# A change to a kernel

A Trainium2 kernel in raw Bass. Each change is traced through the code before it is run; then its result is given, and at the end why.

## The inputs

From the reference program:

~~~python
D_MODEL = 1024
BATCH = 1
SEQ = 512
DEPTH = 1
DEC_BATCH = 1
DEC_SEQ = 1024
PAST_LEN = 128
GRID_W = 64
HEAD_DIM = 64
N_Q_HEADS = 8
N_KV_HEADS = 2
Q_PER_KV = N_Q_HEADS // N_KV_HEADS
ATTN_WIDTH = N_Q_HEADS * HEAD_DIM
KV_WIDTH = N_KV_HEADS * HEAD_DIM
POOL_WINDOWS = (2, 4, 8, 16)
N_POOL_GROUPS = len(POOL_WINDOWS)
POOL_WIDTH = D_MODEL - ATTN_WIDTH
POOL_GROUP_DIM = POOL_WIDTH // N_POOL_GROUPS
MIX_WIDTH = ATTN_WIDTH + POOL_WIDTH
IN_WIDTH = ATTN_WIDTH + 2 * KV_WIDTH + POOL_WIDTH
D_FF = 4 * D_MODEL
Q_BLOCK = 128
ROPE_THETA = 10000.0
EPS = 1e-6
kernel_name = "hymba_attn_pool_encoder"
_drawn_inputs = setup_inputs
def setup_inputs(seed: int = 0) -> dict:
    key = jax.random.key(seed)
    ks = jax.random.split(key, 13)
    f32 = jnp.float32
    def nrm(k, shape, scale):
        return jax.random.normal(k, shape, f32) * scale
    return {
        "x_prompt": nrm(ks[0], (BATCH, SEQ, D_MODEL), 1.0),
        "x_sample": nrm(ks[1], (DEC_BATCH, DEC_SEQ, D_MODEL), 1.0),
        "norm1_g": 1.0 + nrm(ks[2], (DEPTH, D_MODEL), 0.05),
        "w_in": nrm(ks[3], (DEPTH, D_MODEL, IN_WIDTH), D_MODEL ** -0.5),
        "q_norm_g": 1.0 + nrm(ks[4], (DEPTH, HEAD_DIM), 0.05),
        "k_norm_g": 1.0 + nrm(ks[5], (DEPTH, HEAD_DIM), 0.05),
        "w_pool": nrm(ks[6], (DEPTH, N_POOL_GROUPS, POOL_GROUP_DIM, POOL_GROUP_DIM), POOL_GROUP_DIM ** -0.5),
        "pool_scale": 1.0 + nrm(ks[7], (DEPTH, POOL_WIDTH), 0.1),
        "w_out": nrm(ks[8], (DEPTH, MIX_WIDTH, D_MODEL), MIX_WIDTH ** -0.5),
        "norm2_g": 1.0 + nrm(ks[9], (DEPTH, D_MODEL), 0.05),
        "w_up": nrm(ks[10], (DEPTH, D_MODEL, D_FF), D_MODEL ** -0.5),
        "w_down": nrm(ks[11], (DEPTH, D_FF, D_MODEL), D_FF ** -0.5),
    }
def setup_inputs(seed=0):
    import zlib
    import numpy as np
    out = dict(_drawn_inputs(seed))
    spreads = {}
    factors = {'q_norm_g': 8.0, 'k_norm_g': 8.0}
    for name, (base, spread) in spreads.items():
        noise = np.random.default_rng([zlib.crc32(name.encode()), seed]).standard_normal(out[name].shape)
        drawn = base * np.exp(spread * noise) if base else spread * noise
        out[name] = __import__('jax').numpy.asarray(drawn.astype(out[name].dtype))
    for name, factor in factors.items():
        out[name] = (out[name] * factor).astype(out[name].dtype)
    return out
~~~

## The kernel

This version passes the check below. Parts that the changes do not touch are left out, as marked.

~~~python
from contextlib import ExitStack
import numpy as np
import concourse.bass as bass
from concourse import mybir
ALU = mybir.AluOpType
ACT = mybir.ActivationFunctionType
AX = mybir.AxisListType
F32 = mybir.dt.float32
F32R = mybir.dt.float32r
P = 128
D = 1024
KT = D // P
HEAD = 64
NQ, NKV = 8, 2
NQK = NQ + NKV
ATT = NQ * HEAD
QKW = NQK * HEAD
QKVW = ATT + 2 * NKV * HEAD
GROUPS = 4
WINDOWS = (2, 4, 8, 16)
INW = QKVW + GROUPS * P
SEQ_P, SEQ_S = 512, 1024
T = SEQ_P + SEQ_S
TT = T // P
NB = T // 512
FF = 4 * D
FC = P
NCH = FF // FC
STEPS_F = NCH // 2
PAD = 8
WINDOW_STEPS = 2 * sum(g + 2 for g in range(GROUPS))
EPS = 1e-6
SCALE = HEAD ** -0.5
THETA = 10000.0
GRID_W = 64
SEQS = ((0, SEQ_P), (SEQ_P, SEQ_S))
UP0 = (0, SEQ_P + 2 * PAD)
UPW = T + 4 * PAD
def hybrid_layer(nc, x, g1, w_in, gqk, w_pool, pool_scale, w_out, g2, w_up, w_down,
                 ident_d, rope_d, edge_d, y):
    with ExitStack() as ctx:
        def sem(name):
            return ctx.enter_context(nc.semaphore(name))
        def at(name, off, shape, dt=F32):
            return nc.alloc_sbuf_tensor_at(name, [P] + shape, dt, offset=BASE + off)
        BASE = 640
# ... lines 47 to 61 left out
        M = 1536
        X = M
# ... lines 64 to 73 left out
        R = X + 24576 + 4 * GROUPS * UPW
        QT = at("QT", R, [5, T])
        wraw = at("wraw", R, [KT, INW])
        V = at("V", R + 30720, [TT, NKV, 2 * HEAD], F32R)
        S = R + 43008
# ... lines 79 to 82 left out
        W = S + 114688
# ... lines 84 to 87 left out
        KA = [at("KA0", X + 20480, [NKV, SEQ_P], F32R), at("KA1", S + 6144, [NKV, SEQ_S], F32R)]
        KB = [at("KB0", W, [NKV, SEQ_P], F32R), at("KB1", S + 14336, [NKV, SEQ_S], F32R)]
# ... lines 90 to 108 left out
        C = R2 + 65536
# ... lines 110 to 115 left out
        SLOTS = 7
# ... lines 117 to 129 left out
        HID = (A11, A12, S2, S3, S1, A22, S4)
        ps = ctx.enter_context(nc.psum_tensor("ps", [P, 8, 512], F32))
# ... lines 132 to 216 left out
        h2_lo = sem("h2_lo")
# ... lines 218 to 221 left out
        wu_lo = sem("wu_lo")
# ... lines 223 to 225 left out
        up_done = sem("up_done")
        relu_done = sem("relu_done")
# ... lines 228 to 230 left out
        hid_lo = sem("hid_lo")
# ... lines 232 to 234 left out
        FIRST = 1
        block = ctx.enter_context(nc.Block())
        STEPS, GRP = 8, 4
        class Seq:
            def __init__(self, n):
                self.n = n
                self.start, self.len = SEQS[n]
                self.per = 1 if n == 0 else 4
                self.tiles = 1024 // self.len
                self.halves = 2 if n == 0 else 1
                self.kts = self.len // P
            def job(self, pair, idx):
                return NQ // 2 * self.n + pair * self.per + idx
            def turn(self, pair, idx, k):
                return self.job(pair, idx) * STEPS + k
            def group(self, pair, idx, u):
                return self.job(pair, idx) * GRP + u
            def out(self, pair, idx, half):
                return NQ * self.n + pair * self.per * self.halves + idx + half * (self.n == 0)
            def parity(self, pair, idx):
                return (idx if self.n else pair) % 2
            def half_of(self, idx, k):
                return idx % 2 if self.n else k // self.kts
        seqs = [Seq(0), Seq(1)]
        OUTS = NQ + 2 * NQ
        JOBS = seqs[1].job(NQ // 2, 0)
        GROUPS_ALL = seqs[1].group(NQ // 2, 0, 0)
        def pair_kv(pair):
            return pair // (NQ // 2 // NKV)
        def later_job(s, pair, idx, ahead):
            pair, idx = pair + (idx + ahead) // s.per, (idx + ahead) % s.per
            if isinstance(pair, int) and pair >= NQ // 2:
                if s.n == 1:
                    return None
                over = (pair - NQ // 2) * s.per + idx
                return seqs[1], over // seqs[1].per, over % seqs[1].per
            return s, pair, idx
        def scored_in(s, pair, idx, k):
            if k % 2 == 0:
                return None
            later = later_job(s, pair, idx, 1 if k == 1 else 2)
            return later and (*later, (k // 2 + 3) % GRP)
        def transposed_in(s, pair, idx, k):
            if k + 2 < STEPS:
                return s, pair, idx, k + 2
            later = later_job(s, pair, idx, 1)
            return later and (*later, k + 2 - STEPS)
        def exped_in(s, pair, idx, k):
            if k % 2 == 0:
                return None
            later = later_job(s, pair, idx, 1 if k < 4 else 2)
            return later and (*later, (k // 2 + 2) % GRP)
        def inverted_in(s, pair, idx, k):
            if k % 2:
                return None
            if k:
                return exped_in(s, pair, idx, k - 1)
            later = later_job(s, pair, idx, 1)
            return later and (*later, 1)
        def q_split_in(s, pair, idx, k):
            later = later_job(s, pair, idx, 3)
            if not later:
                return None
            if later[0].n:
                return (*later, 0) if k == 4 else None
            return (*later, (k - 4) // 2) if k in (4, 6) else None
        def z_saver(m):
            return (z_act, m // 3 + 1) if m % 3 == 0 else (z_dve, m - m // 3)
        def unit_columns(m):
            g, b = m // NB, m % NB
            s = min(b, 1)
            return g, b, pool_pos(s) + b * 512 - SEQS[s][0]
        def pool_pos(s):
            return UP0[s] + PAD
        OPENS = (0, 1, 3)
        GATHER = (0, 1, 0, 2, 0, 2, 0)
        QUARTERS = ((0, 0), (0, 0), (1, 0), (1, 1), (1, 1), (1, 0), (0, 1))
        def gather_banks(b, o):
            k = (b + GATHER[o]) % 3 * 2
            return ps[:, k:k + 2]
        def acc_quarter(b, half, h):
            t = 4 * b + 2 * half
            return yacc[:, t:t + 2, h * 512:(h + 1) * 512]
        def y_quarter(b, half, h):
            t = 4 * b + 2 * half
            return y[t * P:(t + 2) * P, h * 512:(h + 1) * 512].rearrange("(q p) n -> p q n", p=P)
        @block.sync
        def _(sp):
            def load_x(t, i):
                sp.wait_ge(xs_done, t - 1)
                sp.dma_start(xin[:, i], x[bass.ds(t * P, P)]).then_inc(x_in[i], 16)
# ... lines 326 to 344 left out
            def load_rope(t, i):
                sp.wait_ge(cos_done, FIRST + t - 1)
                sp.wait_ge(sin_done, FIRST + t - 1)
                sp.dma_start(rope[:, i], rope_d[bass.ds(t, 1)].rearrange("a p c h -> (a p) c h")
                             ).then_inc(rope_in[i], 16)
# ... lines 350 to 355 left out
            def double_k(seg, kv):
                a, b = kv * 64, (1 - kv) * 64
                for ready, kx in ((k_hi, KA[seg]), (k_lo, KB[seg])):
                    sp.wait_ge(ready, seg * NKV + kv + 1)
                    sp.dma_start(kx[b:b + 64, kv].bitcast(F32), kx[a:a + 64, kv].bitcast(F32)
                                 ).then_inc(k_dup[seg], 16)
# ... lines 362 to 369 left out
            def move_out(s, pair, idx, half):
                n = s.out(pair, idx, half)
                a, b = half * 64, (1 - half) * 64
                sp.wait_ge(o_copied, n + 1)
                sp.dma_start(o_part[a:a + 64], o_full[b:b + 64, half]).then_inc(o_moved[half], 16)
# ... lines 375 to 406 left out
            def reload(b):
                sp.dma_start(yacc[:, 4 * b:4 * b + 4],
                             y[b * 512:(b + 1) * 512].rearrange("(t p) n -> p t n", p=P)).then_inc(y_in[b], 16)
            def load_wd(n):
                for f in range(2):
                    sp.wait_ge(wu_lo, 2 * n + f + 1)
                    sp.dma_start(wdraw[f][:], w_down[bass.ds((2 * n + f) * P, P)].rearrange("p (h n) -> p h n", h=2)
                                 ).then_inc(wd_in[f], 16)
            def load_wu(n):
                for f in range(2):
                    sp.wait_ge(wd_lo, SLOTS * (n - 1) + 5 + 2 * f)
                    sp.dma_start(wuraw[f][:], w_up[bass.ds(2 * n + f, 1)].rearrange("a p k f -> (a p) k f")
                                 ).then_inc(wu_in[f], 16)
# ... lines 420 to 432 left out
            for b in range(NB):
                for half, h in ((0, 0), (1, 1), (1, 0), (0, 1)):
                    last = max(o for o in range(SLOTS) if QUARTERS[o] == (half, h))
                    sp.wait_ge(acc_done, SLOTS * (NB * (STEPS_F - 1) + b + 1) + last + 1)
                    sp.dma_start(y_quarter(b, half, h), acc_quarter(b, half, h)).then_inc(y_out, 16)
            sp.wait_ge(y_out, 16 * 4 * NB)
        @block.tensor
        def _(pe):
# ... lines 441 to 443 left out
            def three(out, w_hi, w_lo, m_hi, m_lo, start, stop, resumed=False):
                pe.matmul(out, w_hi, m_hi, start=start, stop=False, skip_group_check=resumed)
                pe.matmul(out, w_hi, m_lo, start=False, stop=False, skip_group_check=resumed)
                return pe.matmul(out, w_lo, m_hi, start=False, stop=stop, skip_group_check=resumed)
            def transpose_x(t):
                pe.wait_ge(xs_done, t + 1)
                pe.wait_ge(hT_lo, t)
                for k in range(KT):
                    mm = pe.transpose(psw[:, k * P:(k + 1) * P], xs[:, k * P:(k + 1) * P], ident[:])
                mm.then_inc(xT_done, 1)
            def project_qkv(t, i):
                buf, tok = i // 2, (i % 2) * P
                pe.wait_ge(hT_lo, t + 1)
                pe.wait_ge(qk_copied, FIRST + t)
                for out, c0, c1 in ((ps[:, 2, :], 0, 512), (ps[:, 3, 0:QKVW - 512], 512, QKVW)):
                    if c0:
                        pe.wait_ge(v_lo, FIRST + t)
                    for k in range(KT):
                        if i == 0 and c0 == 0:
                            pe.wait_ge(wi_lo, k + 1)
                        mm = three(out, hThi[buf][:, k, tok:tok + P], hTlo[buf][:, k, tok:tok + P],
                                   wihi[:, k, c0:c1], wilo[:, k, c0:c1], k == 0, k == KT - 1)
                mm.then_inc(qkv_done, 1)
            def project_u(p, buf, between):
                pe.wait_ge(u_saved, FIRST + p)
                pe.wait_ge(wi_u_lo, KT)
                for g in range(GROUPS):
                    between(g)
                    c0 = QKVW + g * P
                    for k in range(KT):
                        mm = three(ps[:, 4 + g // 2, (g % 2) * 256:(g % 2) * 256 + 256],
                                   wihi[:, k, c0:c0 + P], wilo[:, k, c0:c0 + P],
                                   hThi[buf][:, k, :], hTlo[buf][:, k, :], k == 0, k == KT - 1)
                mm.then_inc(u_done, 1)
            def transpose_qk(t, i):
                pe.wait_ge(rope_done, FIRST + t + 1)
                pe.wait_ge(qkT_saved, FIRST + t)
                for j in range(5):
                    mm = pe.transpose(psw[:, 3072 + j * P:3072 + (j + 1) * P],
                                      roped[:, i % 2, 2 * j:2 * j + 2].rearrange("p h d -> p (h d)"), ident[:])
                mm.then_inc(qkT_done, 1)
            def project_block(n, last):
                for i in range(4):
# ... lines 487 to 491 left out
                        def between(g):
                            if g == 2:
                                transpose_qk(t - 1, i - 1)
                            if last and i == 3:
                                first_scores(g)
                        project_u(n * 2 + i // 2, i // 2, between)
                        transpose_qk(t, i)
            def scores(s, pair, idx, u):
# ... lines 500 to 507 left out
                for h in range(2):
# ... lines 509 to 514 left out
                    mm = pe.matmul(out, q, KB[s.n][:, bass.ds(kv, 1), key0:key0 + 512].rearrange("p a c -> p (a c)"),
                                   start=False, stop=True)
                mm.then_inc(s_done, 1)
            def transpose_p(s, pair, idx, k):
                half = s.half_of(idx, k) if s.n == 0 else 0
                if k % s.kts == 0:
                    pe.wait_ge(norm_done, s.group(pair, idx, (half + 1) * GRP // s.halves))
                if k < 2 and not (s.n == 0 and pair == 0):
                    pe.wait_ge(pT_lo, s.turn(pair, idx, k) - 1)
                for qt in range(4):
                    u, c0 = (qt, 0) if s.n else (2 * half + qt // 2, (qt % 2) * 512)
                    c0 += (k % s.kts) * P
                    mm = pe.transpose(ps[:, 4 + k % 3, qt * P:(qt + 1) * P],
                                      prob[s.parity(pair, idx)][:, u, c0:c0 + P], ident[:])
                mm.then_inc(pT_done, 1)
            def values(s, pair, idx, k):
                kt = k % s.kts
# ... lines 532 to 542 left out
            def map_pool(m):
                if m == 0:
                    pe.wait_ge(wp_lo, 1)
                    pe.wait_ge(exp_done, GROUPS_ALL)
                g, b, _ = unit_columns(m)
                pe.wait_ge(d_lo, m + 1)
                if m >= 4:
                    pe.wait_ge(*z_saver(m - 4))
                three(ps[:, m % 4], wphi[:, g], wplo[:, g], dhi[:, m % 4], dlo[:, m % 4],
                      True, True).then_inc(z_done, 1)
            def attend(s, pair, last=False):
                for idx in range(s.per):
                    for k in range(STEPS):
# ... lines 556 to 560 left out
                        if scored_in(s, pair, idx, k):
                            scores(*scored_in(s, pair, idx, k))
                        if not ends:
                            values(s, pair, idx, k)
                        if last and idx == 3:
# ... lines 566 to 568 left out
            def first_scores(u):
                if u == 0:
                    pe.wait_ge(hT_lo, TT)
                if u == 1:
                    pe.wait_ge(qk_copied, FIRST + TT)
                    pe.wait_ge(v_lo, FIRST + TT)
                scores(seqs[0], 0, 0, u)
# ... lines 576 to 595 left out
            def project_out(t, i):
                pe.wait_ge(c_lo, t + 1)
                if not isinstance(t, int) or t >= 2:
                    pe.wait_ge(x2_done, FIRST + t - 1)
                for k in range(KT):
                    if isinstance(t, int) and t == 0:
                        pe.wait_ge(wo_hi, k + 1)
                    for c in (chi, clo):
                        for h in range(2):
                            pe.matmul(ps[:, 2 * i + h], c[:, i, k], wohi[:, k, h * 512:(h + 1) * 512],
                                      start=(k == 0 and c is chi), stop=False)
                for k in range(KT):
                    if isinstance(t, int) and t == 0:
                        pe.wait_ge(wo_lo, k + 1)
                    for h in range(2):
                        mm = pe.matmul(ps[:, 2 * i + h], chi[:, i, k], wolo[:, k, h * 512:(h + 1) * 512],
                                       start=False, stop=(k == KT - 1))
                mm.then_inc(out_done, 1)
            def transpose_x2(t):
                pe.wait_ge(xs2_done, FIRST + t + 1)
                pe.wait_ge(h2_lo, FIRST + t)
                for k in range(KT):
                    mm = pe.transpose(psw[:, 2048 + k * P:2048 + (k + 1) * P], xs2[:, k * P:(k + 1) * P], ident[:])
                mm.then_inc(xT2_done, 1)
            project_out(0, 0)
            with pe.Fori(0, TT // 2 - 1) as h2:
                t = h2 * 2 + 1
                for i in range(2):
                    project_out(t + i, (1 + i) % 2)
                    transpose_x2(t + i - 1)
            project_out(TT - 1, 1)
            transpose_x2(TT - 2)
            def up_block(c, b, f):
                m = c * NB + b
                if isinstance(c, int) and c == 0:
                    pe.wait_ge(h2_lo, FIRST + 4 * (b + 1))
                if b == 0:
                    pe.wait_ge(wu_lo, 2 * c + f + 1)
                if not (isinstance(m, int) and m == 0):
                    pe.wait_ge(relu_done, 2 * m + f - 1)
                for k in range(KT):
                    mm = three(ps[:, 6 + f], wuhi[f][:, k], wulo[f][:, k],
                               h2hi[:, k, b * 512:(b + 1) * 512], h2lo[:, k, b * 512:(b + 1) * 512],
                               k == 0, k == KT - 1)
                mm.then_inc(up_done, 1)
            def down_product(c, b, o):
                m = c * NB + b
                if b == 0:
                    pe.wait_ge(wd_lo, SLOTS * c + o + 1)
                if o == 0:
                    pe.wait_ge(hid_lo, 2 * m + 1)
                if o == 2:
                    pe.wait_ge(hid_lo, 2 * m + 2)
                pe.wait_ge(acc_done, SLOTS * m + (2, 6, SLOTS + 1, SLOTS, SLOTS + 3, SLOTS + 4, SLOTS + 5)[o])
                banks = gather_banks(b, o)
                for j in range(2):
                    tok = slice(j * P, (j + 1) * P)
                    mm = three(banks[:, j], hidhi[:, HID[o], tok], hidlo[:, HID[o], tok], wdhi[o][:], wdlo[o][:],
                               o in OPENS, True, o not in OPENS)
                mm.then_inc(down_done, 1)
            def mlp_chunk(c, last=False):
                for b in range(NB):
                    nxt = (c, b + 1) if b + 1 < NB else None if last else (c + 1, 0)
                    if nxt:
                        up_block(*nxt, 0)
                    for o in range(3):
                        down_product(c, b, o)
                    if nxt:
                        up_block(*nxt, 1)
                    for o in range(3, SLOTS):
                        down_product(c, b, o)
            up_block(0, 0, 0)
            transpose_x2(TT - 1)
            up_block(0, 0, 1)
            mlp_chunk(0)
            with pe.Fori(1, STEPS_F - 1) as c:
                mlp_chunk(c)
            mlp_chunk(STEPS_F - 1, True)
        @block.scalar
        def _(act):
            for count in (qk_copied, u_saved, qkT_saved):
                act.sem_inc(count, FIRST)
            def copy(out, in_, **kw):
                return act.activation(out, in_, ACT.Copy, **kw)
            def square_x(t, i):
                act.wait_ge(x_in[i], 16 * (t // 2) + 16)
                act.wait_ge(msx_done, t)
                act.wait_ge(ssx_done, t)
                act.activation(junk[:], xin[:, i], ACT.Square, scale=D ** -0.5, accum_out=ssx[:]).then_inc(ssx_done, 1)
            def split_hT(t, i):
                act.wait_ge(xT_done, t + 1)
                copy(hThi[i // 2][:, :, (i % 2) * P:(i % 2) * P + P],
                     psw[:, 0:D].rearrange("p (k c) -> p k c", k=KT)).then_inc(hT_hi, 1)
            def split_wi(k):
                act.wait_ge(w_in_in[k], 16)
                copy(wihi[:, k, 0:QKVW], wraw[:, k, 0:QKVW]).then_inc(wi_hi, 1)
            def split_wi_u(k):
                act.wait_ge(w_u_in[k // (KT // 2)], 16)
                copy(wihi[:, k, QKVW:], wraw[:, k, QKVW:]).then_inc(wi_u_hi, 1)
            def save_qkT(t):
                act.wait_ge(qkT_done, FIRST + t + 1)
                copy(QT[:, :, bass.ds(t * P, P)], psw[:, 3072:3072 + 5 * P].rearrange("p (j c) -> p j c", j=5)
                     ).then_inc(qkT_saved, 1)
# ... lines 699 to 712 left out
            def split_k(seg, kv):
                c0, n = SEQS[seg]
                act.wait_ge(qkT_saved, FIRST + (c0 + n) // P)
                act.wait_ge(ssx_done, TT)
                a = kv * 64
                copy(KA[seg][a:a + 64, kv], QT[a:a + 64, 4, c0:c0 + n]).then_inc(k_hi, 1)
            def split_q(s, pair, idx, unit):
                j = s.job(pair, idx)
                half = s.half_of(idx, unit * s.kts)
                a, c0 = half * 64, s.start + idx // 2 * 512
                if not isinstance(j, int) or j >= 2:
                    act.wait_ge(s_done, GRP * (j - 1))
                if isinstance(j, int) and j == 0 and unit == 0:
                    act.wait_ge(xT_done, TT)
                copy(Qs[a:a + 64, 2 * s.parity(pair, idx) + unit], QT[a:a + 64, bass.ds(pair, 1), c0:c0 + 512]
                     .rearrange("p a c -> p (a c)")).then_inc(q_hi, 1)
            def exps(s, pair, idx, u):
                act.wait_ge(max_done, s.group(pair, idx, u) + 1)
                b = s.parity(pair, idx)
                for h in range(s.tiles):
                    c0, q = h * s.len, u * s.tiles + h
                    ins = act.activation(prob[b][:, u, c0:c0 + s.len],
                                         psw[:, (u % 2) * 1024 + c0:(u % 2) * 1024 + c0 + s.len],
                                         ACT.Exp, bias=nmax[:, b, q:q + 1], accum_out=rsum[:, b, q:q + 1])
                ins.then_inc(exp_done, 1)
# ... lines 738 to 777 left out
            def split_p(s, pair, idx, k):
                act.wait_ge(pT_done, s.turn(pair, idx, k) + 1)
                copy(pThi[:, k % 4], ps[:, 4 + k % 3]).then_inc(pT_hi, 1)
            def copy_out(s, pair, idx, half):
                n = s.out(pair, idx, half * (s.n == 0))
                last = s.kts * (half + 1) if s.n == 0 else STEPS
                act.wait_ge(pv_done, s.turn(pair, idx, last))
                if not isinstance(n, int) or n >= 2:
                    act.wait_ge(o_saved, n - 1)
                copy(o_full[:, half], ps[:, 7]).then_inc(o_copied, 1)
            def split_wp():
                act.wait_ge(wp_in, 16)
                act.wait_ge(q_lo[1], 2 * NQ)
                copy(wphi[:], wp_raw[:]).then_inc(wp_hi, 1)
            def split_d(m):
                g, b, c0 = unit_columns(m)
                if m == 0:
                    act.wait_ge(win_step, WINDOW_STEPS)
                if m >= 4:
                    act.wait_ge(z_done, m - 3)
                copy(dhi[:, m % 4], up[:, g, c0:c0 + 512]).then_inc(d_hi, 1)
            def save_z(m):
                g, b, _ = unit_columns(m)
                act.wait_ge(z_done, m + 1)
                copy(concat[:, 4 + g, b * 512:(b + 1) * 512], ps[:, m % 4], scale=pscale[:, g:g + 1]
                     ).then_inc(z_act, 1)
            def split_wo(k):
                act.wait_ge(wo_in[k // 4], 16)
                copy(wohi[:, k], woraw[:, k]).then_inc(wo_hi, 1)
# ... lines 807 to 845 left out
            def split_c(t, i):
                if not isinstance(t, int) or t >= 2:
                    act.wait_ge(out_done, t - 1)
                copy(chi[:, i], concat[:, :, bass.ds(t * P, P)]).then_inc(c_hi, 1)
            def square_x2(t, i):
                act.wait_ge(x2_done, FIRST + t + 1)
                act.wait_ge(ms2_done, t)
                act.wait_ge(ss2_done, t)
                act.activation(junk2[:], x2in[:, i], ACT.Square, scale=D ** -0.5, accum_out=ssx[:]).then_inc(ss2_done, 1)
            def split_h2(t):
                act.wait_ge(xT2_done, t + 1)
                copy(h2hi[:, :, bass.ds(t * P, P)], psw[:, 2048:3072].rearrange("p (k c) -> p k c", k=KT)
                     ).then_inc(h2_hi, 1)
            def hi_wu(c, f):
                act.wait_ge(wu_in[f], 16 * c + 16)
                if not (isinstance(c, int) and c == 0):
                    act.wait_ge(up_done, 2 * (NB * c - 1) + f + 1)
                copy(wuhi[f][:], wuraw[f][:]).then_inc(wu_hi, 1)
            act.wait_ge(z_act, GROUPS)
# ... lines 865 to 870 left out
            square_x2(0, 0)
            hi_wu(0, 0)
            hi_wu(0, 1)
            with act.Fori(0, TT // 2 - 1) as h2:
                t = h2 * 2 + 1
                for i in range(2):
                    split_c(t + i + 1, i % 2)
                    square_x2(t + i, (1 + i) % 2)
                    split_h2(t + i - 1)
            square_x2(TT - 1, 1)
            split_h2(TT - 2)
            split_h2(TT - 1)
            def square_relu(c, b, f):
                n = (c * NB + b) * 2 + f
                act.wait_ge(up_done, n + 1)
                out = hraw[:, A11::A21 - A11] if f == 0 else hraw[:, A12:A22 + 1]
                act.activation(out, ps[:, 6 + f].rearrange("p (a c) -> p a c", a=2), ACT.Relu).then_inc(relu_done, 1)
                act.wait_ge(relu_done, n + 1)
                act.activation(out, out, ACT.Square).then_inc(raw_done, 1)
            def hi_blocks(c, b):
                m = c * NB + b
                act.wait_ge(raw_done, 2 * m + 2)
                act.wait_ge(down_done, SLOTS * m + 6)
                copy(hidhi[:, A11:S1], hraw[:, A11:S1]).then_inc(hid_hi, 1)
            def hi_sums(c, b):
                m = c * NB + b
                act.wait_ge(hid_sum, 4 * m + 4)
                act.wait_ge(down_done, SLOTS * m + SLOTS)
                copy(hidhi[:, S1:], hraw[:, S1:A21]).then_inc(hid_hi, 1)
            def hi_wd(c, o):
                if isinstance(c, int) and c == 0:
                    act.wait_ge(out_done, TT)
                else:
                    act.wait_ge(down_done, SLOTS * NB * c + o + 1)
                if o in (0, 1, 6):
                    act.wait_ge(wd_in[o > 0], 16 * c + 16)
                else:
                    act.wait_ge(wd_sum, 4 * c + {3: 1, 2: 2, 5: 3, 4: 4}[o])
                src = {0: wdraw[0][:, 0], 1: wdraw[1][:, 0], 2: wd_t2[:], 3: wdraw[0][:, 1],
                       4: wdraw[0][:, 0], 5: wdraw[1][:, 0], 6: wdraw[1][:, 1]}[o]
                copy(wdhi[o][:], src).then_inc(wd_hi, 1)
            def mlp_chunk(c, last=False):
                for b in range(NB):
                    nxt = (c, b + 1) if b + 1 < NB else None if last else (c + 1, 0)
                    hi_sums(c, b)
                    if nxt:
                        square_relu(*nxt, 0)
                        if b == 1 and not last:
                            hi_wu(c + 1, 0)
                        if b == 2:
                            for o in range(3):
                                hi_wd(c + 1, o)
                        square_relu(*nxt, 1)
                        if b == 1 and not last:
                            hi_wu(c + 1, 1)
                        if b == 2:
                            for o in (3, 4):
                                hi_wd(c + 1, o)
                        hi_blocks(*nxt)
                        if b == 2:
                            for o in (5, 6):
                                hi_wd(c + 1, o)
            act.wait_ge(ss2_done, TT)
            act.wait_ge(xs2_done, FIRST + TT)
            for i in range(2):
                act.wait_ge(x2_stored[i], 8 * TT)
            square_relu(0, 0, 0)
            hi_wd(0, 0)
            square_relu(0, 0, 1)
            hi_blocks(0, 0)
            for o in range(1, SLOTS):
                hi_wd(0, o)
            mlp_chunk(0)
            with act.Fori(1, STEPS_F - 1) as c:
                mlp_chunk(c)
            mlp_chunk(STEPS_F - 1, True)
        @block.vector
        def _(dve):
            for count in (qk_summed, qn_done, v_lo, h2_lo, x2_done, xs2_done, rope_done, cos_done):
                dve.sem_inc(count, FIRST)
            dve.sem_inc(acc_done, SLOTS)
            def minus(out, a, b):
                return dve.tensor_tensor(out, a, b.bitcast(F32), ALU.subtract)
            def scale_x(t, i):
                dve.wait_ge(rsx_done, t + 1)
                dve.wait_ge(xT_done, t)
                dve.scalar_tensor_tensor(xs[:], xin[:, i], rsx[:, 0:1], g1b[:], ALU.mult, ALU.mult
                                         ).then_inc(xs_done, 1)
            def split_hT(t, i):
                dve.wait_ge(hT_hi, t + 1)
                c0 = (i % 2) * P
                minus(hTlo[i // 2][:, :, c0:c0 + P], psw[:, 0:D].rearrange("p (k c) -> p k c", k=KT),
                      hThi[i // 2][:, :, c0:c0 + P]).then_inc(hT_lo, 1)
            def split_wi(k):
                dve.wait_ge(wi_hi, k + 1)
                minus(wilo[:, k, 0:QKVW], wraw[:, k, 0:QKVW], wihi[:, k, 0:QKVW]).then_inc(wi_lo, 1)
            def split_wi_u(k):
                dve.wait_ge(wi_u_hi, k + 1)
                minus(wilo[:, k, QKVW:], wraw[:, k, QKVW:], wihi[:, k, QKVW:]).then_inc(wi_u_lo, 1)
# ... lines 970 to 983 left out
            def split_k(seg, kv):
                c0, n = SEQS[seg]
                a = kv * 64
                dve.wait_ge(k_hi, seg * NKV + kv + 1)
                minus(KB[seg][a:a + 64, kv], QT[a:a + 64, 4, c0:c0 + n], KA[seg][a:a + 64, kv]
                      ).then_inc(k_lo, 1)
            def split_q(pair, unit):
                a, b = unit * 64, (1 - unit) * 64
                slot = 2 * (pair % 2) + unit
                dve.wait_ge(q_hi, 2 * pair + unit + 1)
                minus(Qs[b:b + 64, slot], QT[a:a + 64, pair, 0:SEQ_P], Qs[a:a + 64, slot]).then_inc(q_lo[0], 1)
            def maxes(s, pair, idx, u):
                dve.wait_ge(s_done, s.group(pair, idx, u) + 1)
                dve.tensor_reduce(nmax[:, s.parity(pair, idx), u * s.tiles:(u + 1) * s.tiles],
                                  psw[:, (u % 2) * 1024:(u % 2) * 1024 + 1024].rearrange("p (q c) -> p q c", c=s.len),
                                  AX.X, ALU.max, negate=True).then_inc(max_done, 1)
            def inverses(s, pair, idx, u):
                b, q0, q1 = s.parity(pair, idx), u * s.tiles, (u + 1) * s.tiles
                dve.wait_ge(exp_done, s.group(pair, idx, u) + 1)
                dve.reciprocal(rinv[:, b, q0:q1], rsum[:, b, q0:q1]).then_inc(inv_done, 1)
# ... lines 1004 to 1044 left out
            def group_values(pair, part):
                k0, k1 = part * 4, part * 4 + 4
                t0 = SEQS[1][0] // P
                dve.tensor_copy(Vg[:, k0:k1], V[:, t0 + k0:t0 + k1, bass.ds(pair_kv(pair), 1), :]
                                .rearrange("p t a d -> p t (a d)").bitcast(F32)).then_inc(vg_done, 1)
            def split_p(s, pair, idx, k):
                dve.wait_ge(pT_hi, s.turn(pair, idx, k) + 1)
                minus(pTlo[:, k % 4], ps[:, 4 + k % 3], pThi[:, k % 4]).then_inc(pT_lo, 1)
            def save_z(m):
                g, b, _ = unit_columns(m)
                dve.wait_ge(z_done, m + 1)
                dve.tensor_scalar(concat[:, 4 + g, b * 512:(b + 1) * 512], ps[:, m % 4],
                                  pscale[:, g:g + 1], None, ALU.mult).then_inc(z_dve, 1)
            def split_wp():
                dve.wait_ge(wp_hi, 1)
                minus(wplo[:], wp_raw[:], wphi[:]).then_inc(wp_lo, 1)
            def split_wo(k):
                dve.wait_ge(wo_hi, k + 1)
                minus(wolo[:, k], woraw[:, k], wohi[:, k]).then_inc(wo_lo, 1)
# ... lines 1064 to 1112 left out
            def split_c(t, i):
                dve.wait_ge(c_hi, t + 1)
                minus(clo[:, i], concat[:, :, bass.ds(t * P, P)], chi[:, i]).then_inc(c_lo, 1)
            def residual(t, i):
                dve.wait_ge(out_done, t + 1)
                dve.wait_ge(x2_in[i], 16 * (t // 2) + 16)
                dve.tensor_tensor(x2in[:, i], x2in[:, i], psw[:, i * 1024:(i + 1) * 1024], ALU.add
                                  ).then_inc(x2_done, 1)
            def scale_x2(t, i):
                dve.wait_ge(rs2_done, t + 1)
                dve.wait_ge(xT2_done, t)
                dve.scalar_tensor_tensor(xs2[:], x2in[:, i], rsx[:, 0:1], g2b[:], ALU.mult, ALU.mult
                                         ).then_inc(xs2_done, 1)
            def split_h2(t):
                dve.wait_ge(h2_hi, t + 1)
                minus(h2lo[:, :, bass.ds(t * P, P)], psw[:, 2048:3072].rearrange("p (k c) -> p k c", k=KT),
                      h2hi[:, :, bass.ds(t * P, P)]).then_inc(h2_lo, 1)
            def lo_wu(c, f):
                dve.wait_ge(wu_hi, 2 * c + f + 1)
                minus(wulo[f][:], wuraw[f][:], wuhi[f][:]).then_inc(wu_lo, 1)
            dve.wait_ge(pv_done, seqs[1].turn(NQ // 2, 0, 0))
            save_z(8)
# ... lines 1135 to 1145 left out
            scale_x2(0, 0)
            lo_wu(0, 0)
            lo_wu(0, 1)
            with dve.Fori(0, TT // 2 - 1) as h2:
                t = h2 * 2 + 1
# ... lines 1151 to 1156 left out
            split_h2(TT - 2)
            scale_x2(TT - 1, 1)
            split_h2(TT - 1)
            def lo_blocks(c, b):
                dve.wait_ge(hid_hi, 2 * (c * NB + b) + 1)
                minus(hidlo[:, A11:S1], hraw[:, A11:S1], hidhi[:, A11:S1]).then_inc(hid_lo, 1)
            def lo_sums(c, b):
                dve.wait_ge(hid_hi, 2 * (c * NB + b) + 2)
                minus(hidlo[:, S1:], hraw[:, S1:A21], hidhi[:, S1:]).then_inc(hid_lo, 1)
            def sum_hid(c, b, k):
                m = c * NB + b
                dve.wait_ge(raw_done, 2 * m + (1 if k == 0 else 2))
                if k >= 2:
                    dve.wait_ge(hid_sum, 4 * m + k)
                out, x1, x2, op = ((S3, A11, A21, ALU.subtract), (S1, A21, A22, ALU.add),
                                   (S2, S1, A11, ALU.subtract), (S4, A12, S2, ALU.subtract))[k]
                dve.tensor_tensor(hraw[:, out], hraw[:, x1], hraw[:, x2], op).then_inc(hid_sum, 1)
            def lo_wd(c, o):
                dve.wait_ge(wd_hi, SLOTS * c + o + 1)
                if o == 2:
                    dve.wait_ge(wd_sum, 4 * c + 4)
                src = {0: wdraw[0][:, 0], 1: wdraw[1][:, 0], 2: wd_t2[:], 3: wdraw[0][:, 1],
                       4: wdraw[0][:, 0], 5: wdraw[1][:, 0], 6: wdraw[1][:, 1]}[o]
                minus(wdlo[o][:], src, wdhi[o][:]).then_inc(wd_lo, 1)
            def accumulate(c, b, o):
                m = c * NB + b
                if isinstance(c, int) and c == 0:
                    dve.wait_ge(y_in[b], 16)
                dve.wait_ge(down_done, SLOTS * (m + 1) + o + 1)
                if o in (1, 4):
                    dve.wait_ge(acc_done, SLOTS * (m + 1) + o)
                q = acc_quarter(b, *QUARTERS[o])
                dve.tensor_tensor(q, q, gather_banks(b, o), ALU.add).then_inc(acc_done, 1)
            def mlp_chunk(c, last=False):
                for b in range(NB):
                    nxt = (c, b + 1) if b + 1 < NB else None if last else (c + 1, 0)
                    lo_blocks(c, b)
                    for k in (1, 2, 3):
                        sum_hid(c, b, k)
                    if b == 2 and not last:
                        lo_wu(c + 1, 1)
                    if b == 0:
                        lo_wd(c, 2)
                    lo_sums(c, b)
                    for o in range(3):
                        accumulate(c, b, o)
                    if nxt:
                        sum_hid(*nxt, 0)
                    if b == 0:
                        for o in range(3, SLOTS):
                            lo_wd(c, o)
                    if b == 1 and not last:
                        lo_wu(c + 1, 0)
                    if b == 2 and not last:
                        for o in range(2):
                            lo_wd(c + 1, o)
                    for o in range(3, SLOTS):
                        accumulate(c, b, o)
            sum_hid(0, 0, 0)
            for o in range(2):
                lo_wd(0, o)
            mlp_chunk(0)
            with dve.Fori(1, STEPS_F - 1) as c:
                mlp_chunk(c)
            mlp_chunk(STEPS_F - 1, True)
        @block.gpsimd
        def _(pool):
            for count in (msqk_done, sin_done):
                pool.sem_inc(count, FIRST)
            pool.memset(mexp[:], -0.5)
            pool.memset(epsx[:], EPS)
            pool.memset(epsqk[:], EPS).then_inc(mexp_set, 1)
            pool.wait_ge(mexp_set, 1)
            def rsqrt_mean(out, tmp, total, eps, started, done, n):
                pool.tensor_tensor(tmp, total, eps, ALU.add).then_inc(started, 1)
                pool.wait_ge(started, n + 1)
                pool.tensor_tensor(out, tmp, mexp[:, 0:tmp.shape[1]], ALU.pow).then_inc(done, 1)
            def norm_x(t):
                pool.wait_ge(ssx_done, t + 1)
                pool.wait_ge(xs_done, t)
                rsqrt_mean(rsx[:], msx[:], ssx[:], epsx[:], msx_done, rsx_done, t)
# ... lines 1238 to 1246 left out
            def window_step(k):
# ... lines 1248 to 1252 left out
                if m <= g:
                    size = n + 2 * PAD - (2 << m) + 1
                    src = up[:, g, UP0[s]:UP0[s] + n + 2 * PAD] if m == 0 else sw[(m + 1) % 2][:]
                    pool.tensor_tensor(sw[m % 2][:, 0:size], src[:, 0:size], src[:, 1 << m:(1 << m) + size],
                                       ALU.add).then_inc(win_step, 1)
# ... lines 1258 to 1269 left out
            def project_block(n, last):
                for i in range(4):
                    t = n * 4 + i
                    if not (last and i >= 1):
                        norm_x(t + 3)
                    pool.wait_ge(qk_summed, FIRST + t + 1)
# ... lines 1276 to 1298 left out
            def normalize(s, pair, idx, u):
                b = s.parity(pair, idx)
                pool.wait_ge(inv_done, s.group(pair, idx, u) + 1)
                for h in range(s.tiles):
                    p = prob[b][:, u, h * s.len:(h + 1) * s.len]
                    q = u * s.tiles + h
                    ins = pool.tensor_scalar(p, p, rinv[:, b, q:q + 1], 1.0, ALU.mult, ALU.mult)
                ins.then_inc(norm_done, 1)
            def split_q(s, pair, idx, normalized):
                a, b = idx % 2 * 64, (1 - idx % 2) * 64
                c0, m = s.start + idx // 2 * 512, s.out(pair, idx, 0) - NQ + 1
                pool.wait_ge(norm_done, normalized)
                if done:
                    pool.wait_ge(win_step, done)
                pool.wait_ge(q_hi, NQ + m)
                pool.tensor_tensor(Qs[b:b + 64, 2 * (idx % 2)], QT[a:a + 64, pair, c0:c0 + 512],
                                   Qs[a:a + 64, 2 * (idx % 2)].bitcast(F32), ALU.subtract).then_inc(q_lo[1], 1)
                pool.wait_ge(q_lo[1], m)
# ... lines 1317 to 1330 left out
            def split_d(m):
                _, _, c0 = unit_columns(m)
                g = m // NB
                pool.wait_ge(d_hi, m + 1)
                pool.tensor_tensor(dlo[:, m % 4], up[:, g, c0:c0 + 512], dhi[:, m % 4].bitcast(F32),
                                   ALU.subtract).then_inc(d_lo, 1)
# ... lines 1337 to 1369 left out
            def norm_x2(t):
                pool.wait_ge(ss2_done, t + 1)
                pool.wait_ge(xs2_done, FIRST + t)
                rsqrt_mean(rsx[:], msx[:], ssx[:], epsx[:], ms2_done, rs2_done, t)
            with pool.Fori(0, TT) as t:
                norm_x2(t)
            def sum_wd(c):
# ... lines 1377 to 1383 left out
                else:
                    pool.wait_ge(down_done, SLOTS * NB * c + 3)
                pool.tensor_tensor(wd_t2[:], b12, b11, ALU.add).then_inc(wd_sum, 1)
                pool.wait_ge(wd_sum, 4 * c + 2)
                pool.wait_ge(wd_lo, SLOTS * c + 2)
                pool.tensor_tensor(b21, b21, wd_t2[:], ALU.subtract).then_inc(wd_sum, 1)
                pool.tensor_tensor(b11, b22, wd_t2[:], ALU.subtract).then_inc(wd_sum, 1)
# ... lines 1391 to 1393 left out
def rope_tables():
    f32 = np.float32
    n_freq = HEAD // 4
    inv = (f32(THETA) ** (-np.arange(n_freq, dtype=f32) / f32(n_freq))).astype(f32)
    out = []
    for _, n in SEQS:
        pos = np.arange(n)
        ids = np.stack([pos // GRID_W, pos % GRID_W], 1).astype(f32)
        ang = (ids[:, :, None] * inv).astype(f32)
        c, s = np.cos(ang), np.sin(ang)
        out.append(np.stack([np.stack([c, c], 2).reshape(n, HEAD), np.stack([-s, s], 2).reshape(n, HEAD)], 1))
    return np.ascontiguousarray(np.concatenate(out).reshape(TT, P, 2, HEAD).astype(f32))
def edge_table():
    n = 4 * PAD
    out = np.zeros((GROUPS, 2 * PAD), np.float32)
    for g, w in enumerate(WINDOWS):
        t = np.arange(n)
        lo, hi = np.clip(t - w // 2, 0, n), np.clip(t - w // 2 + w, 0, n)
        fix = np.float32(w) / (hi - lo).astype(np.float32)
        out[g] = np.concatenate([fix[:PAD], fix[-PAD:]])
    return np.ascontiguousarray(np.broadcast_to(out, (P, GROUPS, 2 * PAD)))
def kernel(x_prompt, x_sample, norm1_g, w_in, q_norm_g, k_norm_g, w_pool, pool_scale, w_out,
# ... lines 1416 to 1437 left out
    args = [nc.dram_tensor(k, v.shape, mybir.dt.from_np(v.dtype), kind="ExternalInput").ap()
            for k, v in arrays.items()]
    y = nc.dram_tensor("out_y", (T, D), F32, kind="ExternalOutput").ap()
# ... lines 1441 to 1445 left out
~~~

## The check

Each version is built for the chip and then run in the instruction-level simulator with its race detector on. The run must end, and the outputs must be finite and agree with the reference within bounds. A version can fail by a data race, a semaphore race, a deadlock, NaN or inf, wrong values, a read of memory that it has not written, or a refusal by the build. The simulator fills memory that was never written with NaN and refuses most reads of bytes that still belong to an earlier tile.

## Change 1, to the kernel above

~~~diff
--- before.py
+++ after.py
@@ -309,6 +309,10 @@
         OPENS = (0, 1, 3)
         GATHER = (0, 1, 0, 2, 0, 2, 0)
         QUARTERS = ((0, 0), (0, 0), (1, 0), (1, 1), (1, 1), (1, 0), (0, 1))
+        def step_after(c, b, ahead, last):
+            if b + ahead < NB:
+                return c, b + ahead
+            return None if last else (c + 1, b + ahead - NB)
         def gather_banks(b, o):
             k = (b + GATHER[o]) % 3 * 2
             return ps[:, k:k + 2]
@@ -625,19 +629,21 @@
                     transpose_x2(t + i - 1)
             project_out(TT - 1, 1)
             transpose_x2(TT - 2)
-            def up_block(c, b, f):
+            def up_block(c, b, f, ks=range(KT)):
                 m = c * NB + b
-                if isinstance(c, int) and c == 0:
-                    pe.wait_ge(h2_lo, FIRST + 4 * (b + 1))
-                if b == 0:
-                    pe.wait_ge(wu_lo, 2 * c + f + 1)
-                if not (isinstance(m, int) and m == 0):
-                    pe.wait_ge(relu_done, 2 * m + f - 1)
-                for k in range(KT):
+                if ks[0] == 0:
+                    if isinstance(c, int) and c == 0:
+                        pe.wait_ge(h2_lo, FIRST + 4 * (b + 1))
+                    if b == 0:
+                        pe.wait_ge(wu_lo, 2 * c + f + 1)
+                    if not (isinstance(m, int) and m == 0):
+                        pe.wait_ge(relu_done, 2 * m + f - 1)
+                for k in ks:
                     mm = three(ps[:, 6 + f], wuhi[f][:, k], wulo[f][:, k],
                                h2hi[:, k, b * 512:(b + 1) * 512], h2lo[:, k, b * 512:(b + 1) * 512],
                                k == 0, k == KT - 1)
-                mm.then_inc(up_done, 1)
+                if ks[-1] == KT - 1:
+                    mm.then_inc(up_done, 1)
             def down_product(c, b, o):
                 m = c * NB + b
                 if b == 0:
@@ -655,18 +661,17 @@
                 mm.then_inc(down_done, 1)
             def mlp_chunk(c, last=False):
                 for b in range(NB):
-                    nxt = (c, b + 1) if b + 1 < NB else None if last else (c + 1, 0)
-                    if nxt:
-                        up_block(*nxt, 0)
-                    for o in range(3):
+                    nxt, nxt2 = step_after(c, b, 1, last), step_after(c, b, 2, last)
+                    for o in range(SLOTS):
                         down_product(c, b, o)
-                    if nxt:
-                        up_block(*nxt, 1)
-                    for o in range(3, SLOTS):
-                        down_product(c, b, o)
+                        if o < 4 and nxt:
+                            up_block(*nxt, 1, range(2 * o, 2 * o + 2))
+                        if o >= 4 and nxt2:
+                            up_block(*nxt2, 0, range(3 * (o - 4), min(3 * (o - 4) + 3, KT)))
             up_block(0, 0, 0)
             transpose_x2(TT - 1)
             up_block(0, 0, 1)
+            up_block(0, 1, 0)
             mlp_chunk(0)
             with pe.Fori(1, STEPS_F - 1) as c:
                 mlp_chunk(c)
@@ -883,6 +888,8 @@
             def square_relu(c, b, f):
                 n = (c * NB + b) * 2 + f
                 act.wait_ge(up_done, n + 1)
+                if not (isinstance(c, int) and c == b == 0):
+                    act.wait_ge(hid_lo, 2 * (c * NB + b) - 1)
                 out = hraw[:, A11::A21 - A11] if f == 0 else hraw[:, A12:A22 + 1]
                 act.activation(out, ps[:, 6 + f].rearrange("p (a c) -> p a c", a=2), ACT.Relu).then_inc(relu_done, 1)
                 act.wait_ge(relu_done, n + 1)
@@ -911,35 +918,41 @@
                 copy(wdhi[o][:], src).then_inc(wd_hi, 1)
             def mlp_chunk(c, last=False):
                 for b in range(NB):
-                    nxt = (c, b + 1) if b + 1 < NB else None if last else (c + 1, 0)
-                    hi_sums(c, b)
+                    nxt, nxt2 = step_after(c, b, 1, last), step_after(c, b, 2, last)
+                    if b == 1 and not last:
+                        hi_wu(c + 1, 0)
+                    if b == 2 and not last:
+                        for o in range(4):
+                            hi_wd(c + 1, o)
                     if nxt:
-                        square_relu(*nxt, 0)
-                        if b == 1 and not last:
-                            hi_wu(c + 1, 0)
-                        if b == 2:
-                            for o in range(3):
-                                hi_wd(c + 1, o)
                         square_relu(*nxt, 1)
-                        if b == 1 and not last:
-                            hi_wu(c + 1, 1)
-                        if b == 2:
-                            for o in (3, 4):
-                                hi_wd(c + 1, o)
+                    if b == 1 and not last:
+                        hi_wu(c + 1, 1)
+                    if b == 2 and not last:
+                        hi_wd(c + 1, 4)
+                    if nxt:
                         hi_blocks(*nxt)
-                        if b == 2:
-                            for o in (5, 6):
-                                hi_wd(c + 1, o)
+                    if b == 2 and not last:
+                        for o in (5, 6):
+                            hi_wd(c + 1, o)
+                    if nxt:
+                        hi_sums(*nxt)
+                    if nxt2:
+                        square_relu(*nxt2, 0)
             act.wait_ge(ss2_done, TT)
             act.wait_ge(xs2_done, FIRST + TT)
             for i in range(2):
                 act.wait_ge(x2_stored[i], 8 * TT)
             square_relu(0, 0, 0)
             hi_wd(0, 0)
+            hi_wd(0, 1)
             square_relu(0, 0, 1)
             hi_blocks(0, 0)
-            for o in range(1, SLOTS):
+            hi_wd(0, 3)
+            hi_sums(0, 0)
+            for o in (2, 5, 4, 6):
                 hi_wd(0, o)
+            square_relu(0, 1, 0)
             mlp_chunk(0)
             with act.Fori(1, STEPS_F - 1) as c:
                 mlp_chunk(c)
@@ -1189,31 +1202,47 @@
                 dve.tensor_tensor(q, q, gather_banks(b, o), ALU.add).then_inc(acc_done, 1)
             def mlp_chunk(c, last=False):
                 for b in range(NB):
-                    nxt = (c, b + 1) if b + 1 < NB else None if last else (c + 1, 0)
-                    lo_blocks(c, b)
-                    for k in (1, 2, 3):
-                        sum_hid(c, b, k)
-                    if b == 2 and not last:
-                        lo_wu(c + 1, 1)
-                    if b == 0:
-                        lo_wd(c, 2)
+                    nxt = step_after(c, b, 1, last)
                     lo_sums(c, b)
-                    for o in range(3):
-                        accumulate(c, b, o)
+                    accumulate(c, b, 0)
                     if nxt:
                         sum_hid(*nxt, 0)
                     if b == 0:
-                        for o in range(3, SLOTS):
-                            lo_wd(c, o)
+                        lo_wd(c, 5)
+                    if b == 2 and not last:
+                        lo_wd(c + 1, 0)
+                    accumulate(c, b, 1)
+                    if b == 0:
+                        lo_wd(c, 6)
                     if b == 1 and not last:
                         lo_wu(c + 1, 0)
                     if b == 2 and not last:
-                        for o in range(2):
-                            lo_wd(c + 1, o)
-                    for o in range(3, SLOTS):
-                        accumulate(c, b, o)
+                        lo_wd(c + 1, 1)
+                    accumulate(c, b, 2)
+                    accumulate(c, b, 3)
+                    if b == 2 and not last:
+                        lo_wd(c + 1, 2)
+                    accumulate(c, b, 4)
+                    if nxt:
+                        for k in (1, 2, 3):
+                            sum_hid(*nxt, k)
+                    if b == 1 and not last:
+                        lo_wu(c + 1, 1)
+                    if b == 2 and not last:
+                        lo_wd(c + 1, 3)
+                    accumulate(c, b, 5)
+                    if nxt:
+                        lo_blocks(*nxt)
+                    if b == 2 and not last:
+                        lo_wd(c + 1, 4)
+                    accumulate(c, b, 6)
             sum_hid(0, 0, 0)
-            for o in range(2):
+            lo_wd(0, 0)
+            lo_wd(0, 1)
+            for k in (1, 2, 3):
+                sum_hid(0, 0, k)
+            lo_blocks(0, 0)
+            for o in (2, 3, 4):
                 lo_wd(0, o)
             mlp_chunk(0)
             with dve.Fori(1, STEPS_F - 1) as c:
~~~

### Trace

1. Hunks in order.
- `step_after` is a pure Python index helper.
- PE `up_block` gains `ks`. Its waits go with the first piece and the `up_done` increment with the last. It touches banks 6 and 7.
- PE `mlp_chunk` interleaves the up pieces (block b+1 f=1, block b+2 f=0) with the seven products. `up_block(0, 1, 0)` joins the prologue.
- ACT `square_relu` gains a wait on `hid_lo`; it writes `hraw`.
- ACT `mlp_chunk` and prologue: new order of `hi_wd`, `hi_wu`, `hi_blocks`, `hi_sums`, `square_relu` (`wd_hi`, `wu_hi`, `hid_hi`, `relu_done`, `raw_done`).
- DVE `mlp_chunk` and prologue: new order of `lo_wd`, `lo_wu`, `sum_hid`, `lo_blocks`, `lo_sums`, `accumulate` (`wd_lo`, `wu_lo`, `hid_sum`, `hid_lo`, `acc_done`).

2. Do the PE pieces cover k 0..7 exactly? For f=1, o=0..3 give 0-1, 2-3, 4-5, 6-7. For f=0, o=4,5,6 give 0-2, 3-5, 6-7. `start` is at k=0 and `stop` at k=7, in banks 6 and 7. The products interleaved with them write `gather_banks`, at most banks 0 to 5, so a product's `start` clears no bits in 6 or 7. The Trainium skill's PSUM page confines that clear to the written bank. The coverage holds.

3. Is a bank of 6/7 overwritten before its relu has read it? `up_block(0,1,0)` has m=1, f=0 and waits `relu_done` >= 1, the relu of (0,0,0). `up_block(0,1,1)` waits for 2, and `up_block(0,2,0)` for 3. The relu order on ACT is (0,0,0), (0,0,1), (0,1,0), (0,1,1), (0,2,0), which matches. The PE order of `up_done` is the same, and `square_relu` waits n+1. At the last chunk, b=1 gives `nxt2` None and b=2 gives both None, on PE and on ACT alike.

4. Is `hraw` overwritten too early? `square_relu(0,1,0)` now runs before `lo_sums(0,0)` is known to be done. It writes only A11 and A21 and waits `hid_lo` >= 1, which `lo_blocks(0,0)` gives after `sum_hid` k=0..3 were issued. `lo_blocks(0,0)` itself waits on `hid_hi`. `lo_sums` reads `hraw[:, S1:A21]`, which excludes A21 and, going by the `A11:S1` and `A12:A22 + 1` slices, A11. Then `square_relu(0,1,1)` writes A12 and A22, whose readers are the same `lo_blocks` and instructions before it. The new wait is what covers these writes.

5. Weights of the next chunk: `hi_wu(c+1,0)` waits `up_done` >= 2(3(c+1)-1)+1 = 6c+5. That increment is `up_block(c,2,0)`, finished in PE's b=0, so ACT at b=1 gets it. f=1 needs 6c+6, made in PE's b=1 by products 0 to 3. `lo_wu` follows on DVE, and PE's `up_block(c+1,0,0)` in b=1, o=4 waits for it. DVE reaches `lo_wu(c+1,0)` after `accumulate(c,1,1)`, which needs only product 1. No cycle appears in the printed lines.

6. `lo_wd` and `hi_wd` are tied by a count: `dve.wait_ge(wd_hi, SLOTS * c + o + 1)`. The count names slot o only if ACT issues the slots as 0,1,2,...,6. In `mlp_chunk` the ACT order is `range(4)`, then 4, then 5, 6: ascending, so the steady loop agrees.

7. The ACT prologue, by hand: `hi_wd(0, 0)` gives `wd_hi` 1; `hi_wd(0, 1)` 2; `hi_wd(0, 3)` 3; then `hi_sums(0, 0)`; then `for o in (2, 5, 4, 6)` gives slot 2 count 4, slot 5 count 5, slot 4 count 6, slot 6 count 7.

8. The DVE prologue: `lo_wd(0,0)` waits 1 and `lo_wd(0,1)` waits 2, both right. After `lo_blocks(0,0)` comes `lo_wd(0,2)`, waiting `wd_hi` >= 3. Three is reached by slot 3's copy. The instruction reads `wdhi[2]`, which ACT writes only at count 4. Does another wait close this? Its second wait is `wd_sum` >= 4. Pool's increments 3 and 4 need `wd_sum` >= 2 and `wd_lo` >= 2, plus left-out waits in the first part of `sum_wd`. The printed third and fourth sums wait on nothing that `hi_wd(0,2)` increments beyond those counts, and `wd_lo` >= 2 is met by slots 0 and 1. `lo_blocks(0,0)` waits `hid_hi` >= 1, from `hi_blocks(0,0)`, which precedes even `hi_wd(0,3)`. So nothing printed orders ACT's write of `wdhi[2]` before the DVE read.

9. Could ACT be ordered ahead through `hi_sums`? That raises `hid_hi` to 2, but only `lo_sums(0,0)` waits for 2, and it stands in `mlp_chunk` after `lo_wd(0,2)`. The edge comes too late.

10. The same for slot 4: `lo_wd(0,4)` waits `wd_hi` >= 5, met by slot 5's copy, while `wdhi[4]` is written at count 6. `lo_wd(0,3)` waits 4, and slot 3 is in by count 3. `lo_wd(0,5)` waits 6 and `lo_wd(0,6)` waits 7, both good. Two unordered pairs thus remain, slots 2 and 4.

11. Would the run stop earlier by deadlock? Prologue `hi_wd(0,1)` needs `wd_in[1]`, loaded after `wu_lo` >= 2, which DVE gives before its MLP part. Slot 3 needs `wd_sum` 1. `hi_sums(0,0)` needs `hid_sum` >= 4, issued by DVE before `lo_blocks`, and `down_done` >= 7, which the count SLOTS*(m+1) in `accumulate` implies is its starting value (the presetting lines are left out). PE's first product needs `wd_lo` >= 1 and `hid_lo` >= 1, both from the prologue. No stop is found ahead of `lo_wd(0,2)`.

12. Weighing: the slot 2 pair comes first, and the missing edge is there on every schedule. The values read may be stale bytes of `wdhi[2]`, giving wrong results or a NaN, but the unordered ACT write and DVE read of the same SBUF bytes is what a race detector meets first. `wd_hi` is incremented by one engine in queue order, so the fault is in the memory pair rather than in the semaphore. The forecast is a data race on `wdhi[2]`, with `wdhi[4]` behind it.

Verdict before the run: it fails with a data race (chance of passing: 3 in 100).

### Result

The version read memory that it had not written, or went out of bounds.

~~~text
RuntimeError: Attempt to read data for sbuf tensor wdhi2_121 (id: 78) accessed memory that's potentially conflicting with
  - wolo_111 (line 45, 
~~~

## Trying a fix

Steps 8 and 10 found it: `wdhi2_121` in the message is the slot 2 copy, read with `wd_hi` at 3 before its write. The bytes still belong to `wolo_111`; the message is cut there. ACT's prologue must issue the slots in ascending order.

~~~diff
--- before.py
+++ after.py
@@ -949,7 +949,7 @@
             square_relu(0, 0, 1)
             hi_blocks(0, 0)
-            hi_wd(0, 3)
+            hi_wd(0, 2)
             hi_sums(0, 0)
-            for o in (2, 5, 4, 6):
+            for o in range(3, SLOTS):
                 hi_wd(0, o)
             square_relu(0, 1, 0)
~~~

Each `wd_hi` count from 1 to 7 now names the slot that `lo_wd` reads, so slots 2 and 4 are both closed. The new risk is a stop: `hi_wd(0, 2)` waits for `wd_sum` 2 ahead of `hi_sums(0, 0)`, and slot 4 waits for 4. Pool's printed waits for these need only `wd_lo` 2, which DVE gives earlier. Left-out waits in `sum_wd` and aliased buffers remain the doubt, and a small one. Chance of passing: 88 in 100.

The patched version failed with a data race.

~~~text
RaceCondition: Single-core race (core 0)
WRITE(hraw_136) without proper synchronization with prior op READ(hraw_136) which is DVE instruction #530, but this WRITE is only synchronized with DVE instructions through #526.
Prior Instruction I-6459 : DVE TensorTensor wait:S[hid_hi]>=2 out=[dt.float32r@hidlo_135_set+768:[[1792, 128], [1, 1024]]] in=[dt.float32@hraw_136_set+768:[[2048, 128], [1, 1024]], dt.float32@hidhi_134_set+768:[[1792, 128], [1, 1024]]] op=AluOpType.subtract  update:S[hid_lo]++1
Current Instruction I-6464 : DVE TensorTensor wait:S[raw_done]>=3 out=[dt.float32@hraw_136_set+1024:[[2048, 128], [1, 256]]] in=[dt.float32@hraw_136_set:[[2048, 128], [1, 256]], dt.float32@hraw_136_set+1792:[[2048, 128], [1, 256]]] op=AluOpType.subtract  update:S[hid_sum]++1
Prior Instruction Traceback:
  File
~~~

### A second try, on top of the first

The first fault is gone; one it hid now shows, which the trace did not find. The message names a DVE write, I-6464, that waits for `raw_done` 3: `sum_hid(0, 1, 0)` writing S3 of `hraw_136`. The prior read is DVE #530, I-6459, `lo_sums(0, 0)`, which waits for `hid_hi` 2 and reads S1 to S4. DVE is known complete only through #526; the traceback is cut. Formerly `accumulate(c, b, 2)` stood between them: product 2 waits for `hid_lo` 2m+2, hence for `lo_sums`. Moving `sum_hid(*nxt, 0)` up behind `accumulate(c, b, 0)` lost that; product 0 asks only for `hid_lo` 2m+1. A repair must supply the wait. Inside `sum_hid`, with m the new block, `hid_lo` >= 2m covers every call and keeps the new order.

~~~diff
--- before.py
+++ after.py
@@ -1180,4 +1180,6 @@
                 m = c * NB + b
                 dve.wait_ge(raw_done, 2 * m + (1 if k == 0 else 2))
+                if k == 0:
+                    dve.wait_ge(hid_lo, 2 * m)
                 if k >= 2:
                     dve.wait_ge(hid_sum, 4 * m + k)
~~~

`lo_sums` of block m-1 raises `hid_lo` to 2m, so the write to S3 follows its read, and the later writes to S1, S2 and S4 follow as well. That increment is earlier in DVE's own queue, so the wait cannot stop the run; at m=0 it asks for 0. What remains is a third fault in the reordered steady loop, above all in left-out buffer aliases or in Pool's first sum. The printed counts there agree, so passing is likelier. Chance of passing: 83 in 100.

The patched version passed the check.

The passing run, in the simulator and not on a chip, confirms both patches together: ascending slot counts, and `lo_sums` of the previous block finished before S3 is written. The second cures its race with no surplus order; no run tested it alone, and none showed slot 4 failing. The first gives up the copy of slot 3 ahead of `hi_sums(0, 0)`. The second makes `sum_hid(*nxt, 0)` wait for `lo_sums`.

## Why change 1 failed

The rule for the first fault is the code's own counting convention: a `wd_hi` of n+1 stands for slot n only if ACT copies in ascending order. Before the change the prologue did so, with `for o in range(1, SLOTS)`. The refusal itself is the check's ownership rule.

The rule for the second, borne out by the race detector, is that queue order on DVE does not order a write after an earlier read there. A wait that leads back to that read's completion, or an explicit drain, must stand between them, and product 0 leads back only to `lo_blocks`.

A chip would be exposed to the first fault too. The Trainium skill's architecture overview calls unsynchronised access by independent engines a real hazard, and stale `wolo` data would give a wrong `wdlo[2]` (not run). No run shows whether a chip would meet the second fault.

The trace in hindsight. Steps 7 to 10 reached the first cause with correct counts. The wrong step is 12: "the unordered ACT write and DVE read of the same SBUF bytes is what a race detector meets first". It assumed that the write and the read would be reported as a pair, and took the bytes of an early read for stale bytes of `wdhi[2]`, without asking whether they still belonged to an earlier tile.

The check states that most reads of bytes still belonging to an earlier tile are refused. The prologue holds the first write of `wdhi[2]`, and it stands behind `hi_sums(0, 0)`, while DVE needs only `lo_blocks(0, 0)` and met counts. That refusal was the better forecast, though the exact timing is not printed.

Step 4 is incomplete. It checks ACT's writes to `hraw` and misses DVE's own write of S3, which the change moved ahead of the accumulate that had protected it. The run after the first try reported exactly that pair as a race, so the first repair alone could not pass.

To carry over. When a change reorders producers that share one counting semaphore, recount which buffer each awaited value stands for, prologue included. If the unordered read is of a buffer's first write over reused memory, expect the ownership check as well as the race detector. When an instruction moves up its own queue, check which wait it leaves behind: queue order alone did not satisfy the race detector.
